# A change to a kernel

A Trainium2 kernel in Tile for eight cores. Each change is traced through the code before it is run; then its result is given, and at the end why.

## The inputs

From the reference program:

~~~python
D_MODEL = 1024
BATCH = 1
SEQ = 256
DEPTH = 2
ATTN_HEADS = 8
HEAD_DIM = 64
ATTN_WIDTH = ATTN_HEADS * HEAD_DIM
CONV_GROUPS = 8
CONV_WIDTH = D_MODEL - ATTN_WIDTH
CONV_KERNEL = 31
MIX_IN = 3 * ATTN_WIDTH + 2 * CONV_WIDTH
ROPE_THETA = 10000.0
MOBA_BLOCK = 256
MOBA_TOPK = 3
MOBA_Q_CHUNK = 32
PEER_HEADS = 8
PEER_NKEYS = 128
PEER_EXPERTS = PEER_NKEYS * PEER_NKEYS
PEER_QDIM = 256
PEER_HALF = PEER_QDIM // 2
PEER_TOPK = 16
PEER_TOK_CHUNK = 128
DEEPNORM_ALPHA = (2 * DEPTH) ** 0.25
DEEPNORM_BETA = (8 * DEPTH) ** -0.25
LN_EPS = 1e-5
kernel_name = "hymba_moba_conformer_peer_deepnorm"
_drawn_inputs = setup_float32
def setup_float32(seed: int = 0) -> dict:
    key = jax.random.key(0)
    ks = jax.random.split(key, 16)
    f32 = jnp.float32
    x = jax.random.normal(ks[0], (BATCH, SEQ, D_MODEL), f32)
    col_scale = jnp.concatenate([
        jnp.ones((2 * ATTN_WIDTH,), f32),
        jnp.full((ATTN_WIDTH,), DEEPNORM_BETA, f32),
        jnp.ones((2 * CONV_WIDTH,), f32)])
    w_in = jax.random.normal(ks[1], (DEPTH, D_MODEL, MIX_IN), f32) * D_MODEL ** -0.5 * col_scale
    conv_w = jax.random.normal(ks[2], (DEPTH, CONV_KERNEL, CONV_WIDTH), f32) * CONV_KERNEL ** -0.5
    conv_b = 0.01 * jax.random.normal(ks[3], (DEPTH, CONV_WIDTH), f32)
    conv_ln_g = 1.0 + 0.01 * jax.random.normal(ks[4], (DEPTH, CONV_WIDTH), f32)
    conv_ln_b = 0.01 * jax.random.normal(ks[5], (DEPTH, CONV_WIDTH), f32)
    w_out = jax.random.normal(ks[6], (DEPTH, D_MODEL, D_MODEL), f32) * D_MODEL ** -0.5 * DEEPNORM_BETA
    ln1_g = 1.0 + 0.01 * jax.random.normal(ks[7], (DEPTH, D_MODEL), f32)
    ln1_b = 0.01 * jax.random.normal(ks[8], (DEPTH, D_MODEL), f32)
    peer_wq = jax.random.normal(ks[9], (DEPTH, D_MODEL, PEER_HEADS * PEER_QDIM), f32) * D_MODEL ** -0.5
    peer_keys = jax.random.normal(ks[10], (DEPTH, PEER_HEADS, 2, PEER_NKEYS, PEER_HALF), f32) * PEER_HALF ** -0.5
    peer_u = jax.random.normal(ks[11], (DEPTH, PEER_EXPERTS, D_MODEL), f32) * D_MODEL ** -0.5
    peer_v = jax.random.normal(ks[12], (DEPTH, PEER_EXPERTS, D_MODEL), f32) * DEEPNORM_BETA
    ln2_g = 1.0 + 0.01 * jax.random.normal(ks[13], (DEPTH, D_MODEL), f32)
    ln2_b = 0.01 * jax.random.normal(ks[14], (DEPTH, D_MODEL), f32)
    return {"x": x, "w_in": w_in, "conv_w": conv_w, "conv_b": conv_b,
            "conv_ln_g": conv_ln_g, "conv_ln_b": conv_ln_b, "w_out": w_out,
            "ln1_g": ln1_g, "ln1_b": ln1_b, "peer_wq": peer_wq, "peer_keys": peer_keys,
            "peer_u": peer_u, "peer_v": peer_v, "ln2_g": ln2_g, "ln2_b": ln2_b}
def setup_float32(seed=0):
    import zlib
    import numpy as np
    out = dict(_drawn_inputs(seed))
    spreads = {}
    factors = {'conv_b': 2.841, 'conv_ln_g': 3.419, 'conv_ln_b': 3.476}
    for name, (base, spread) in spreads.items():
        noise = np.random.default_rng([zlib.crc32(name.encode()), seed]).standard_normal(out[name].shape)
        drawn = base * np.exp(spread * noise) if base else spread * noise
        out[name] = __import__('jax').numpy.asarray(drawn.astype(out[name].dtype))
    for name, factor in factors.items():
        out[name] = (out[name] * factor).astype(out[name].dtype)
    return out
def setup_inputs():
    return {k: jnp.asarray(v).astype(jnp.bfloat16) for k, v in setup_float32(0).items()}
~~~

## The kernel

This version passes the check below. Parts that the changes do not touch are left out, as marked.

~~~python
import contextlib
import numpy as np
import concourse.bass as bass
from concourse import mybir
from concourse.masks import make_causal_mask, make_identity
F32 = mybir.dt.float32
BF16 = mybir.dt.bfloat16
F16 = mybir.dt.float16
I32 = mybir.dt.int32
ALU = mybir.AluOpType
ACTF = mybir.ActivationFunctionType
AX = mybir.AxisListType
P = 128
NC = 8
T = 256
TL = 32
KD = 8
ALPHA = 4.0 ** 0.25
EPS = 1e-5
NEG = -3.0e38
CORES = ("core_a", "core_b", "hbm")
def input_shard_spec():
    return {
        "conv_w": (None, None, CORES),
        "conv_b": (None, CORES),
        "peer_wq": (None, None, CORES),
        "peer_keys": (None, CORES, None, None, None),
        "peer_u": (None, CORES, None),
        "peer_v": (None, CORES, None),
    }
def _rope_tables():
    pos = np.arange(T, dtype=np.float32)
    inv = np.power(np.float32(10000.0), -np.arange(0, 64, 2, dtype=np.float32) / np.float32(64))
    ang = pos[None, :] * inv[:, None]
    c, s = np.cos(ang), np.sin(ang)
    cos = np.concatenate([c, c], 0)
    sin = np.concatenate([-s, s], 0)
    tab = np.zeros((P, 2, T), np.float16)
    tab[:64, 0], tab[64:, 0] = cos * 0.125, cos
    tab[:64, 1], tab[64:, 1] = sin * 0.125, sin
    return tab
def kernel(tc, ins, outs):
    nc = tc.nc
    V, S, G, PE, SP = nc.vector, nc.scalar, nc.gpsimd, nc.tensor, nc.sync
# ... lines 45 to 47 left out
    SYNC = mybir.DependencyInfo(mybir.DependencyClass.Sync, mybir.DependencyReason.DATA)
    es = contextlib.ExitStack()
    with es:
        pool = lambda name, bufs: es.enter_context(tc.sbuf_pool(name=name, bufs=bufs))
        cst = pool("cst", 1)
# ... lines 53 to 58 left out
        ps = es.enter_context(tc.psum_pool(name="ps", bufs=8))
        es.enter_context(tc.manual_schedule())
        cvd = xch.tile([P, 4, TL], F16, name="cvd")
        mxa = xch.tile([P, 4, TL], F16, name="mxa")
        x1d = xch.tile([P, NC, KD, TL], F16, name="x1d")
        tkd = [xch.tile([16, NC, 3, 16], BF16, name=f"tkd{j}") for j in range(2)]
        gd = [xch.tile([P, NC, 16, 16], BF16, name=f"gd{j}") for j in range(2)]
        yd = [xch.tile([P, 1024], BF16, name=f"yd{j}") for j in range(2)]
        xv = x1d[:].rearrange("p r k t -> p (r k t)").rearrange("p (j r k t) -> p j r k t", j=2, r=NC, k=KD)
        xm = x1d[:].rearrange("p r k t -> p (r k t)").rearrange("p (j k t) -> p j k t", j=16, k=KD)
        fin = x1d[:].rearrange("p r k t -> p (r k t)").bitcast(BF16)
        fin = fin.rearrange("p (r c) -> p r c", r=NC)
        wo = wk.tile([P, NC, 1024], BF16, name="wo")
        x_sb = wk.tile([P, 2, 1024], BF16, name="x_sb", tag="gs0")
        SP.dma_start(out=x_sb[:, 0, :], in_=x_in[0, 0:P, :])
        S.dma_start(out=x_sb[:, 1, :], in_=x_in[0, P:2 * P, :])
        S.preload_act_table_set("natural_log_exp_and_others")
        cprm = cst.tile([64, 2, 64], BF16, name="cprm")
        S.dma_start(out=cprm[0:62, 0, :], in_=ins["conv_w"].rearrange("l t c -> (l t) c"))
        S.dma_start(out=cprm[62:64, 0, :], in_=ins["conv_b"][:, :])
        prm = cst.tile([80, P], BF16, name="prm")
        for i, n in enumerate(("conv_ln_g", "conv_ln_b")):
            for l in range(2):
                S.dma_start(out=prm[64 + 8 * i + 4 * l:68 + 8 * i + 4 * l, :].rearrange("q (r p) -> q r p", p=16),
                            in_=ins[n][l].rearrange("(r q p) -> q r p", r=NC, q=4))
        pid = SP.partition_id()
        vpid = V.partition_id()
        def load_win(l):
            w = wk.tile([P, KD, 576], BF16, name="w_in_t")
            src = w_in[l].rearrange("(k p) c -> p k c", p=P)
            def one(j, c0):
                return lambda: SP.dma_start(out=w[:, :, c0:c0 + 64], in_=src[:, :, bass.ds(pid * 64 + 512 * j, 64)])
            return w, [one(j, c0) for j, c0 in ((4, 384), (3, 256), (0, 0), (1, 64), (2, 512))]
        def prep_win(w, part):
            if part == 0:
                V.tensor_copy(out=w[:, :, 448:512], in_=w[:, :, 384:448])
                V.tensor_copy(out=w[:, :, 320:384], in_=w[:, :, 256:320])
                return
            src = w[:, :, 0:128].rearrange("p k (g h d) -> p k g h d", g=2, h=2)
            dst = w[:, :, 128:256].rearrange("p k (g h d) -> p k g h d", g=2, h=2)
            for h in range(2):
                for g in range(2):
                    V.tensor_copy(out=dst[:, :, g, h, :], in_=src[:, :, g, 1 - h, :])
        w0, wl = load_win(0)
# ... lines 103 to 105 left out
        rope = cst.tile([P, 2, T], F16, name="rope")
        SP.dma_start(out=rope[:], in_=rope_d[:])
        LQ = []
        def fill(n, inst=None):
            for i in range(n):
                if not LQ:
                    return
                d = LQ.pop(0)()
                if i == 0 and inst is not None:
                    tc.add_manual_dep(d.ins, inst.ins.name, SYNC, reason="pace the prefetch")
        def q_wo(l):
            t = wo
            def one(h, q):
                return lambda: SP.dma_start(
                    out=t[:, 4 * (1 - h) + q, :],
                    in_=w_out[l, 512 * h:512 * h + 512, :].rearrange("(r q p) d -> q r p d", r=NC, q=4)[q])
            LQ.extend(one(h, q) for h in (1, 0) for q in range(4))
        wq_t, ky_t, us, vs = {}, {}, {0: [], 1: []}, {0: [], 1: []}
        def q_wq(l):
            wq_t[l] = t = wk.tile([P, KD, T], BF16, name="wq")
            ky_t[l] = ky = wk.tile([P, 2, P], BF16, name="ky")
            src = ins["peer_wq"][l].rearrange("(k p) c -> p k c", p=P)
            LQ.append(lambda: SP.dma_start(out=ky[:], in_=ins["peer_keys"][l, 0].rearrange("c k d -> k c d")))
            LQ.append(lambda: SP.dma_start(out=t[:, 0:4], in_=src[:, 0:4]))
            LQ.append(lambda: SP.dma_start(out=t[:, 4:8], in_=src[:, 4:8]))
        def q_u(l, a, b):
            def one(e):
                def f():
                    if l == 0 and e >= 8:
                        t = p_v.tile([P, 1024], BF16, name="vt")
                    else:
                        t = p_unat.tile([P, 1024], BF16, name="un")
                    us[l].append(t)
                    return SP.dma_start(out=t[:], in_=ins["peer_u"][l, e * P:(e + 1) * P, :])
                return f
            LQ.extend(one(e) for e in range(a, b))
        def q_v(l, a=0, b=16):
            def one(e):
                def f():
                    t = p_v.tile([P, 1024], BF16, name="vt")
                    vs[l].append(t)
                    return SP.dma_start(out=t[:], in_=ins["peer_v"][l, e * P:(e + 1) * P, :])
                return f
            LQ.extend(one(e) for e in range(a, b))
# ... lines 150 to 156 left out
        wsrc = cst.tile([P, 256], BF16, name="wsrc")
        V.memset(wsrc[:], 0.0)
        ident = cst.tile([P, P], BF16, name="ident")
        make_identity(nc, ident[:])
        cmask = cst.tile([P, P], BF16, name="cmask")
        make_causal_mask(nc, cmask[:], mask_val=-1e30)
        i2 = cst.tile([P, P], BF16, name="i2")
        G.tensor_copy(out=i2[:], in_=ident[:])
        G.tensor_copy(out=i2[0:64, 64:128], in_=ident[0:64, 0:64])
        G.tensor_copy(out=i2[64:128, 0:64], in_=ident[64:128, 64:128])
        U = wk.tile([P, 30 + T], F16, name="U")
        G.memset(U[:], 0.0)
        cc = es.enter_context(tc.collective(
            replica_groups=[list(range(8))],
            shared_outs=[cvd[:], mxa[:], x1d[:], tkd[0][:], tkd[1][:], gd[0][:], gd[1][:],
                         yd[0][:], yd[1][:]], sems=24))
        cpt = cst.tile([P, 64], F32, name="cpt")
        def build_w2(l):
            w2 = cst.tile([P, 16], BF16, name=f"w2_{l}")
            V.memset(w2[:], 0.0)
            V.tensor_copy(out=w2[0:64, 0:16], in_=cpt[0:64, 31 * l:31 * l + 31:2])
            V.tensor_copy(out=w2[64:128, 0:15], in_=cpt[64:128, 31 * l + 1:31 * l + 31:2])
            return w2
        def diag(eng, D, w2, a, b):
            eng.tensor_tensor(out=D[:, a:b], in0=i2[:].unsqueeze(1).to_broadcast([P, b - a, P]),
                              in1=w2[:, a:b].unsqueeze(2).to_broadcast([P, b - a, P]), op=ALU.mult)
        def warm(n, cols=256):
            if n:
                wt = ps.tile([P, 512], F32, name="wt", tag="ps")
                for _ in range(n):
                    PE.matmul(wt[:, 0:cols], lhsT=ident[:], rhs=wsrc[:, 0:cols], start=True, stop=True)
        xT0 = wk.tile([P, NC, KD, TL], BF16, name="xT0", tag="gs1")
        warm(11)
        V.tensor_copy(out=cprm[:, 1, :], in_=cprm[:, 0, :])
        for k2 in range(4):
            tp = ps.tile([P, 2, T], BF16, name="tpx", tag="ps")
            for kk in range(2):
                k = 2 * k2 + kk
                for a in range(2):
                    PE.transpose(tp[:, kk, a * P:(a + 1) * P], x_sb[:, a, k * P:(k + 1) * P], ident[:])
            f = S.copy if k2 % 2 else V.tensor_copy
            f(out=xT0[:, :, 2 * k2:2 * k2 + 2, :].rearrange("p r k t -> p k r t"),
              in_=tp[:].rearrange("p k (r t) -> p k r t", r=NC))
            if k2 == 0:
                pt2 = ps.tile([P, 512], BF16, name="pt2", tag="ps")
                PE.transpose(pt2[:, 0:64], cprm[:].rearrange("p d c -> p (d c)"), ident[0:64, 0:64])
                V.tensor_copy(out=cpt[:], in_=pt2[:, 0:64])
                w2_0 = build_w2(0)
        D0 = cst.tile([P, 16, P], BF16, name="convD")
        diag(G, D0, w2_0, 0, 10)
        prep_win(w0, 0)
        diag(V, D0, w2_0, 10, 16)
        warm(5)
        ones_d = cst.tile([P, P], BF16, name="ones_d")
        G.memset(ones_d[:], 1.0 / 1024.0)
        ones_c = cst.tile([P, P], BF16, name="ones_c")
        G.memset(ones_c[:], 1.0 / 512.0)
        epst = cst.tile([P, 1], F32, name="epst")
        G.memset(epst[:], EPS)
        onet = cst.tile([P, 1], F32, name="onet")
        G.memset(onet[:], 1.0)
        iota_k = cst.tile([P, P], I32, name="iota_k")
        G.iota(iota_k[:], pattern=[[1, P]], base=0, channel_multiplier=0)
        iota_2 = cst.tile([P, P, 2], BF16, name="iota_2")
        G.iota(iota_2[:], pattern=[[1, P], [0, 2]], base=0, channel_multiplier=0,
               allow_small_or_imprecise_dtypes=True)
        iota_i = cst.tile([P, 16, 16], BF16, name="iota_i")
        G.iota(iota_i[:], pattern=[[1, 16], [0, 16]], base=0, channel_multiplier=0,
               allow_small_or_imprecise_dtypes=True)
        blocks = ((0, 1, 0, 16, 0), (1, 16, 0, 1, 16), (1, 4, 1, 8, 31), (4, 8, 1, 3, 52))
        io = cst.tile([P, 60], I32, name="io")
# ... lines 228 to 230 left out
        selM = cst.tile([P, 16], BF16, name="selM")
        prt = cst.tile([P, 80], F32, name="prt")
        ident_a = cst.tile([P, P], F16, name="ident_a")
        eyem = cst.tile([P, KD, 4], BF16, name="eyem")
        blk = cst.tile([64, 64], F32, name="blk")
        gts = []
        def load_g4():
            g4 = wk.tile([4, 512], BF16, name="g4", tag="wq")
            gts.append(g4)
            for i, n in enumerate(("ln2_g", "ln2_b")):
                d = SP.dma_start(out=g4[:, i * T:(i + 1) * T], in_=ins[n][1].rearrange("(a c) -> a c", c=T))
            return d
        def final_consts():
            G.tensor_scalar(out=ident_a[:], in0=ident[:], scalar1=ALPHA, scalar2=None, op0=ALU.mult)
            G.memset(eyem[:], 0.0)
            for a in range(4):
                G.memset(eyem[:, 2 * a:2 * a + 2, a:a + 1], 1.0)
            tb = wk.tile([64, 16], F32, name="tb")
            V.tensor_reduce(out=tb[:], in_=ident[0:64, 0:64].rearrange("p (t b) -> p t b", b=4), axis=AX.X, op=ALU.add)
            V.tensor_scalar(out=blk[:].rearrange("p (t b) -> p t b", b=4),
                            in0=tb[:].unsqueeze(2).to_broadcast([64, 16, 4]), scalar1=1.0 / 1024.0, scalar2=None, op0=ALU.mult)
            sel4 = wk.tile([4, 16, 4], BF16, name="sel4")
            V.tensor_copy(out=sel4[:], in_=ident[0:4, 0:4].unsqueeze(1).to_broadcast([4, 16, 4]))
            return sel4
        lnp = prt[:, 0:64].rearrange("p (a l k) -> p a l k", a=4, l=2)
        def late_params():
            pt = ps.tile([P, 512], BF16, name="pt", tag="ps")
            PE.transpose(pt[:, 0:80], prm[:], ident[0:80, 0:80])
            V.tensor_copy(out=prt[:], in_=pt[:, 0:80])
            with nc.allow_low_precision("sums of one nonzero term"):
                V.tensor_reduce(out=selM[:], in_=ident[:].rearrange("p (r t) -> p t r", r=NC), axis=AX.X, op=ALU.add)
        res = wk2.tile([P, KD, TL], F32, name="rn")
        def bc_t(ap, n):
            return ap.unsqueeze(1).to_broadcast([ap.shape[0], n, ap.shape[1]])
        def bc_k(ap, n, m=TL):
            return ap.unsqueeze(2).to_broadcast([ap.shape[0], n, m])
        def norm(x, st, g, b, out_t, n, nm, mid=None, m=TL, pl=None):
            pl = pl or wk
            xc = x[1]
            sm = pl.tile([P, m], F32, name="sm" + nm)
            V.tensor_copy(out=sm[:], in_=st[:, 0, :])
            yield
            msq = pl.tile([P, m], F32, name="msq" + nm)
            V.tensor_tensor(out=msq[:], in0=sm[:], in1=sm[:], op=ALU.mult)
            yield
            var = pl.tile([P, m], F32, name="var" + nm)
            V.tensor_tensor(out=var[:], in0=st[:, 1, :], in1=msq[:], op=ALU.subtract)
            lv = pl.tile([P, m], F32, name="lv" + nm)
            S.activation(out=lv[:], in_=var[:], func=ACTF.Ln, bias=epst[:, 0:1])
            rs = pl.tile([P, m], F32, name="rs" + nm)
            S.activation(out=rs[:], in_=lv[:], func=ACTF.Exp, scale=-0.5)
            yield
            V.tensor_tensor(out=xc[:], in0=x[0][:], in1=bc_t(sm[:], n), op=ALU.subtract)
            yield
            V.tensor_tensor(out=xc[:], in0=xc[:], in1=bc_k(g, n, m), op=ALU.mult)
            if mid:
                mid()
            yield
            V.tensor_tensor(out=xc[:], in0=xc[:], in1=bc_t(rs[:], n), op=ALU.mult)
            yield
            return V.tensor_tensor(out=out_t[:], in0=xc[:], in1=bc_k(b, n, m), op=ALU.add)
        def ln_a(h):
            sq = wk2.tile([P, KD, 16], BF16, name="sq")
            S.activation(out=sq[:], in_=h[:], func=ACTF.Square)
            hb = wk2.tile([P, KD, 16], BF16, name="hb")
            V.tensor_copy(out=hb[:], in_=h[:])
            return sq, hb
        def ln_b(sq, hb):
            st = ps.tile([P, 2, 16], F32, name="st", tag="ps")
            for k in range(KD):
                PE.matmul(st[:, 0, :], lhsT=ones_d[:], rhs=hb[:, k, :], start=k == 0, stop=k == KD - 1)
            for k in range(KD):
                PE.matmul(st[:, 1, :], lhsT=ones_d[:], rhs=sq[:, k, :], start=k == 0, stop=k == KD - 1)
            return st
        def ln_c(h, st, l, which, rn, send):
            xb = wk2.tile([P, KD, 16], F16, name="xb")
            x_i = yield from norm((h, h), st, lnp[:, 2 * which, l, :], lnp[:, 2 * which + 1, l, :], xb, KD, "d", m=16, pl=wk2)
            send(xb, x_i)
            G.tensor_tensor(out=rn, in0=h[:], in1=bc_k(lnp[:, 2 * which + 1, l, :], KD, 16), op=ALU.add)
        def run(*gens):
            gens = list(gens)
            while gens:
                for g in list(gens):
                    try:
                        next(g)
                    except StopIteration:
                        gens.remove(g)
        sem_i = [0]
        def exchange(dst, src, load=0, after=None, **kw):
            sem = cc.sems[sem_i[0]]
            sem_i[0] += 1
            inc = cc.remote_dma_broadcast_einops(dst, src, remote_sem=sem, **kw)
            cc.wait_inc(sem, inc, acquire=[dst])
            fill(load, after)
        uTs = {0: [], 1: []}
        pend = []
        def bgE(n=99, mode="AV"):
            for i in range(min(n, len(pend))):
                l, tp = pend.pop(0)
                uT = p_uT.tile([P, KD, P], BF16, name="uT")
                (S.copy if mode[i % len(mode)] == "A" else V.tensor_copy)(out=uT[:], in_=tp[:])
                uTs[l].append(uT)
        done_u = {0: 0, 1: 0}
        def bgT(l, n):
            for _ in range(n):
                e = done_u.get(l, 16)
                if e >= 16:
                    return
                done_u[l] += 1
                while len(us[l]) <= e:
                    fill(1)
                tp = ps.tile([P, KD, P], BF16, name="tpu", tag="ps")
                for k in range(KD):
                    PE.transpose(tp[:, k, :], us[l][e][:, k * P:(k + 1) * P], ident[:])
                pend.append((l, tp))
        wfs = {}
        def fold_t(l):
            wq, ky = wq_t[l], ky_t[l]
            tpk = ps.tile([P, 2, P], BF16, name="tpk", tag="ps")
            for hf in range(2):
                PE.transpose(tpk[:, hf, :], ky[:, hf, :], ident[:])
            tpq = []
            for hf in range(2):
                tp = ps.tile([P, 1024], BF16, name="tpq", tag="ps")
                for k in range(KD):
                    PE.transpose(tp[:, k * P:(k + 1) * P], wq[:, k, hf * P:(hf + 1) * P], ident[:])
                tpq.append(tp)
            return tpk, tpq
        def fold_e(tpk, tpq):
            kyT = wk.tile([P, 2, P], BF16, name="kyT")
            wqT = wk.tile([P, 2, 1024], BF16, name="wqT")
            V.tensor_copy(out=kyT[:], in_=tpk[:])
            S.copy(out=wqT[:, 0, :], in_=tpq[0][:])
            V.tensor_copy(out=wqT[:, 1, :], in_=tpq[1][:])
            return wqT, kyT
        late = []
        def fold_m(l, wqT, kyT, a=0, b=4, eng="AVAV"):
            if a == 0:
                wfs[l] = wk.tile([P, KD, T], F16, name="wf")
            for i in range(a, b):
                fp = ps.tile([P, 2, T], F32, name="fp", tag="ps")
                for kk in range(2):
                    k = 2 * i + kk
                    for hf in range(2):
                        PE.matmul(fp[:, kk, hf * P:(hf + 1) * P], lhsT=wqT[:, hf, k * P:(k + 1) * P],
                                  rhs=kyT[:, hf, :], start=True, stop=True)
                ev = lambda f=(S.copy if eng[i] == "A" else V.tensor_copy), i=i, fp=fp: f(
                    out=wfs[l][:, 2 * i:2 * i + 2, :], in_=fp[:])
                if eng[i] == "L":
                    late.append(ev)
                else:
                    ev()
        pjs = {}
        def proj_j(c0, j):
            if j == 0:
                pjs[c0] = ps.tile([P, T], F32, name="pj", tag="ps")
            o = pjs[c0][:].rearrange("p (r j t) -> p j r t", r=NC, j=2)[:, j]
            for k in range(KD):
                PE.matmul(o, lhsT=w[:, k, c0:c0 + P], rhs=xv[:, j, :, k, :], start=k == 0, stop=k == KD - 1)
        eg = wk.tile([P, T], F32, name="eg")
        def part(ap, j):
            return ap if j is None else ap.rearrange("p (r j t) -> p j r t", r=NC, j=2)[:, j]
        def gate_s(j, g_ps):
            e = part(eg[:], j)
            S.activation(out=e, in_=part(g_ps[:], j), func=ACTF.Exp, scale=-1.0)
            S.activation(out=e, in_=e, func=ACTF.Ln, bias=onet[:, 0:1])
            S.activation(out=e, in_=e, func=ACTF.Exp, scale=-1.0)
        def gate_u(j, a_ps):
            for p0, c0 in ((0, 30), (64, 29)):
                V.tensor_tensor(out=part(U[p0:p0 + 64, c0:c0 + T], j), in0=part(a_ps[p0:p0 + 64, :], j),
                                in1=part(eg[p0:p0 + 64, :], j), op=ALU.mult)
        def relay_j(xk, j):
            V.tensor_copy(out=xk[:].rearrange("p k (r j t) -> p j k r t", r=NC, j=2)[:, j],
                          in_=xv[:, j].rearrange("p r k t -> p k r t"))
        LD = dict(conv=4, attn=9, x1=(0, 11), tk=(5, 4), g=(7, 5), y=(6, 5), x2=(1, 7))
        w, D = w0, D0
        for l in range(2):
            nl = l + 1
            def proj(c0):
                if l:
                    proj_j(c0, 1)
                    return pjs[c0]
                t = ps.tile([P, T], F32, name="pj", tag="ps")
                for k in range(KD):
                    PE.matmul(t[:], lhsT=w[:, k, c0:c0 + P], rhs=xT0[:, :, k, :], start=k == 0, stop=k == KD - 1)
                return t
# ... lines 417 to 419 left out
            if l == 0:
                prep_win(w, 1)
                xk = wk.tile([P, KD, T], BF16, name="xk")
# ... lines 423 to 431 left out
            r1 = wk.tile([P, T], F32, name="r1")
# ... lines 433 to 436 left out
            cv = ps.tile([P, T], F32, name="cv", tag="ps")
            for j in range(16):
                m_cv = PE.matmul(cv[:], lhsT=D[:, j, :], rhs=U[:, 2 * j:2 * j + T], start=j == 0, stop=j == 15)
            r2 = wk.tile([P, T], F32, name="r2")
            V.tensor_tensor(out=r2[:], in0=sw_ps[:], in1=rope[:, 1, :], op=ALU.mult)
            qk = wk.tile([P, T], BF16, name="qk")
            V.tensor_tensor(out=qk[:], in0=r1[:], in1=r2[:], op=ALU.add)
            kk_ = wk.tile([64, T], BF16, name="kk_")
            V.tensor_copy(out=kk_[:], in_=qk[64:128, :])
            bgE(1, "V")
            mixc = wk.tile([64, NC, TL], F16, name="mixc")
# ... lines 448 to 451 left out
            for a in range(2):
                n = P * (a + 1)
                s_ps = ps.tile([P, T], F32, name="s_ps", tag="ps")
                PE.matmul(s_ps[:, 0:n], lhsT=qk[0:64, a * P:(a + 1) * P], rhs=kk_[:, 0:n], start=True, stop=False)
                PE.matmul(s_ps[:, n - P:n], lhsT=ident[:], rhs=cmask[:], start=False, stop=True)
                nmx = wk2.tile([P, 1], F32, name="nmx")
                V.tensor_reduce(out=nmx[:], in_=s_ps[:, 0:n], axis=AX.X, op=ALU.max, negate=True)
                pe_ = wk2.tile([P, T], BF16, name="pe_")
                ssum = wk2.tile([P, 1], F32, name="ssum")
# ... lines 461 to 463 left out
            v_sb = wk.tile([P, 2, 64], BF16, name="v_sb")
            vp = ps.tile([P, 2, 64], F32, name="vps", tag="ps")
# ... lines 466 to 473 left out
            ptps = ps.tile([P, 2, T], BF16, name="ptps", tag="ps")
            pT = wk.tile([P, 2, T], BF16, name="pT", tag="r1")
            for a in range(2):
                n = P * (a + 1)
                rin = wk2.tile([P, 1], F32, name="rin")
# ... lines 479 to 482 left out
                else:
                    csq = wk.tile([P, 4, TL], BF16, name="csq")
                    S.activation(out=csq[:], in_=cvd[:], func=ACTF.Square)
                    st = ps.tile([P, 2, TL], F32, name="stc", tag="ps")
# ... lines 487 to 494 left out
            cn = wk.tile([P, 4, TL], F32, name="cn", tag="r2")
# ... lines 496 to 500 left out
            o_ps = ps.tile([64, T], F32, name="o_ps", tag="ps")
            PE.matmul(o_ps[:, 0:T], lhsT=v_sb[:, 0], rhs=pT[:, 0, :], start=True, stop=False)
            PE.matmul(o_ps[:, P:T], lhsT=v_sb[:, 1], rhs=pT[:, 1, P:T], start=False, stop=True)
            def send_attn():
                mixa = wk.tile([64, NC, TL], F16, name="mixa")
                a_i = V.tensor_copy(out=mixa[:].rearrange("p s t -> p (s t)"), in_=o_ps[:])
                exchange(mxa[:], mixa[:], LD["attn"] if l == 0 else 7, a_i, rearrange="R (q p) S c -> S (R p) q c", sizes=dict(q=4, p=16))
            if l == 0:
                fold = fold_t(0)
            else:
                bgT(1, 3)
            mxc = wk.tile([P, 4, TL], F16, name="mxc")
            run(cnorm)
            ce = wk.tile([P, 4, TL], F32, name="ce")
            S.activation(out=ce[:], in_=cn[:], func=ACTF.Exp, scale=-1.0)
            S.activation(out=ce[:], in_=ce[:], func=ACTF.Ln, bias=onet[:, 0:1])
            S.activation(out=ce[:], in_=ce[:], func=ACTF.Exp, scale=-1.0)
            V.tensor_tensor(out=mxc[:], in0=cn[:], in1=ce[:], op=ALU.mult)
            if l == 0:
                V.tensor_copy(out=res[:], in_=xT0[:, bass.ds(vpid, 1), :, :].rearrange("p o k t -> p (o k) t"))
                fold = fold_e(*fold)
            bgE(3, "AVA")
            if l == 0:
                bgT(0, 1)
            op = ps.tile([P, KD, TL], F32, name="op", tag="ps")
# ... lines 526 to 531 left out
            for j in range(2):
                h = wk2.tile([P, KD, 16], F32, name="h2", tag="sk")
# ... lines 534 to 538 left out
            res = wk2.tile([P, KD, TL], F32, name="rn")
# ... lines 540 to 556 left out
            if l == 0:
                fold_m(0, *fold)
                bgT(0, 3)
                bgE(3, "AVA")
                bgT(0, 3)
                w2_1 = build_w2(1)
                D = cst.tile([P, 16, P], BF16, name="convD")
                diag(G, D, w2_1, 0, 16)
            else:
                bgT(1, 5)
                bgE(mode="VAAAAAAA")
            x1k = wk.tile([P, 2, KD, NC, 16], F16, name="x1k", tag="xk")
            for j in range(2):
# ... lines 570 to 572 left out
            H = wk.tile([P, 16, T], BF16, name="H")
# ... lines 574 to 576 left out
            def hmm(e, j0, n):
                if e % 2 == 0 and j0 == 0:
                    hps.append(ps.tile([P, 2, T], F32, name="hp", tag="ps"))
                hp = hps[e // 2]
                for k in range(KD):
                    PE.matmul(hp[:, e % 2, 128 * j0:128 * (j0 + n)], lhsT=uTs[l][e][:, k, :], rhs=xm[:, 8 * j0:8 * (j0 + n), k, :],
                              start=k == 0, stop=k == KD - 1)
                if e % 2 and j0 + n == 2:
                    gelu_q.append((hp, e - 1))
# ... lines 586 to 600 left out
            def flush_gelu():
                while gelu_q:
                    hp, e = gelu_q.pop(0)
                    S.activation(out=H[:, e:e + 2, :], in_=hp[:], func=ACTF.Gelu)
            sps = []
            for j in range(2):
                for e in range(2):
                    hmm(e, j, 1)
                sp = ps.tile([P, 2, P], F32, name="sp", tag="ps")
# ... lines 610 to 616 left out
            def topk(j):
                sk = wk2.tile([P, 2, P], F32, name="sk")
# ... lines 619 to 622 left out
                M = wk2.tile([P, 2, 16], F32, name="M")
                sk2 = wk2.tile([P, 2, P], F32, name="sk2")
# ... lines 625 to 633 left out
                cb = wk2.tile([P, 60], F32, name="cb")
# ... lines 635 to 643 left out
                ti = wk2.tile([P, 2, 16], I32, name="ti")
                V.tensor_scalar(out=ti[:], in0=M[:].bitcast(I32), scalar1=127, scalar2=None, op0=ALU.bitwise_and)
                tibx = wk2.tile([P, 2, 16, 16], BF16, name="tibx")
                G.tensor_copy(out=tibx[:], in_=ti[:].unsqueeze(3).to_broadcast([P, 2, 16, 16]))
                yield
                B = wk2.tile([P, 16], F32, name="B")
                cb2 = wk2.tile([P, 60], F32, name="cb2")
# ... lines 651 to 653 left out
                nb0 = wk2.tile([P, 1], F32, name="nb0")
# ... lines 655 to 658 left out
                ge = wk2.tile([P, 16], F32, name="ge")
                zs = wk2.tile([P, 1], F32, name="zs")
                S.activation(out=ge[:], in_=B[:], func=ACTF.Exp, bias=nb0[:, 0:1], accum_out=zs[:, 0:1])
                ab = wk2.tile([P, 2, 16], I32, name="ab")
# ... lines 663 to 666 left out
                abb = wk2.tile([P, 2, 16], BF16, name="abb")
                V.tensor_copy(out=abb[:], in_=ab[:])
                yield
                eq = wk2.tile([P, 2, 16, 16], BF16, name="eq")
# ... lines 671 to 674 left out
                rz = wk2.tile([P, 1], F32, name="rz")
                V.reciprocal(out=rz[:], in_=zs[:])
                yield
                tk = wk2.tile([P, 3, 16], BF16, name="tk")
# ... lines 679 to 684 left out
            def gather_a(j):
                tsrc = wk2.tile([16, 3, NC, 16], BF16, name="tsrc")
                r = V.tensor_copy(out=tsrc[:], in_=tkd[j][:].rearrange("p r q k -> p q r k"))
                tq = ps.tile([P, 3, 16], BF16, name="tq", tag="ps")
                for q in range(3):
                    PE.transpose(tq[:, q, :], tsrc[:, q].rearrange("p r k -> p (r k)"), ident[0:16, 0:16])
                tqs.append(tq)
            def gather_b(j):
                qT = wk2.tile([P, 3, 16], BF16, name="qT")
                V.tensor_copy(out=qT[:], in_=tqs[j][:])
                qvs.append(qT[:].rearrange("p q (b t) -> p q b t", t=2))
                gsl.append(wk.tile([P, NC, 16, 16], BF16, name="gs", tag=f"gs{j}"))
            ohs = {}
            def oh_v(j, c, eng=V):
                shp = [P, 4, P, 2]
                io2 = iota_2[:].unsqueeze(1).to_broadcast(shp)
                bq = lambda q: qvs[j][:, q, 4 * c:4 * c + 4, :].unsqueeze(2).to_broadcast(shp)
                ohb = wk2.tile([P, 4, P, 2], BF16, name="ohb")
                oha = wk2.tile([P, 4, P, 2], BF16, name="oha")
                V.tensor_tensor(out=oha[:], in0=io2, in1=bq(0), op=ALU.is_equal)
                V.tensor_tensor(out=ohb[:], in0=io2, in1=bq(1), op=ALU.is_equal)
                eng.tensor_tensor(out=oha[:], in0=oha[:], in1=bq(2), op=ALU.mult)
                ohs[j, c] = oha, ohb
            def oh_p(j, c):
                oha, ohb = ohs[j, c]
                for hf in range(2):
                    gp = ps.tile([P, 4, P], F32, name="gp", tag="ps")
                    for t in range(4):
                        b, u = 2 * hf + t // 2, t % 2
                        PE.matmul(gp[:, t, :], lhsT=ohb[:, b, :, u], rhs=oha[:, b, :, u], start=True, stop=True)
                    t0 = 8 * c + 4 * hf
                    g_i[0] = S.copy(out=gsl[j][:, :, :, t0:t0 + 4].rearrange("p s i t -> p t (s i)"), in_=gp[:])
            def send_g(j):
                exchange(gd[j][:], gsl[j][:], LD["g"][j], g_i[0], rearrange="R p S i t -> S p R i t")
# ... lines 719 to 732 left out
            def run_h(i):
                while e_next[0] < steps[i]:
                    he(e_next[0])
                    e_next[0] += 1
# ... lines 737 to 753 left out
            def gate(j):
                gh = wk.tile([P, 16, P], BF16, name="gh", tag=("wqT", "xk")[j])
                for q in range(4):
                    v = V.tensor_tensor(
                        out=gh[:, 4 * q:4 * q + 4, :].rearrange("p i (r t) -> p i r t", r=NC),
                        in0=H[:, 4 * q:4 * q + 4, 128 * j:128 * j + 128].rearrange("p i (r t) -> p i r t", r=NC),
                        in1=gd[j][:, :, 4 * q:4 * q + 4, :].rearrange("p r i t -> p i r t"), op=ALU.mult)
                ghs.append(gh)
            def g1():
                oh_p(1, 1)
                send_g(1)
                gate(1)
            gate(0)
            y0_hooks = {(0, 2): lambda: oh_p(1, 0), (0, 4): g1}
            def ymm(j, hooks={}):
                gh = ghs[j]
                segs = ((0, 512), (512, 512)) if j == 0 else ((0, 512), (512, 256), (768, 256))
                yp = [ps.tile([P, n], F32, name="yp", tag="ps") for _, n in segs]
                order = [(e, i) for e in range(16) for i in range(2)] if j == 0 else [(e, i) for i in range(3) for e in range(16)]
                ys = wk2.tile([P, 1024], BF16, name="ys")
                for e, i in order:
                    while len(vs[l]) <= e:
                        fill(1)
                    o, n = segs[i]
                    PE.matmul(yp[i][:], lhsT=gh[:, e, :], rhs=vs[l][e][:, o:o + n], start=e == 0, stop=e == 15)
                    if e == 15:
                        y_i = (V.tensor_copy if i == 1 else S.copy)(out=ys[:, o:o + n], in_=yp[i][:])
                    if (i, e) in hooks:
                        hooks[i, e]()
                exchange(yd[j][:], ys[:], LD["y"][j], y_i, rearrange="R (S p) c -> S (R p) c")
            if l == 0:
                res2 = wk2.tile([P, KD, TL], F32, name="rn")
                hs = {}
                def ln2_a(j, after=lambda: None):
                    yr = ps.tile([P, KD, 16], F32, name="yr", tag="ps")
                    for k in range(KD):
                        PE.matmul(yr[:, k, :], lhsT=yd[j][:, k * P:(k + 1) * P], rhs=selM[:], start=True, stop=True)
                    h = wk2.tile([P, KD, 16], F32, name="h2", tag="sk")
                    V.scalar_tensor_tensor(out=h[:], in0=res[:, :, 16 * j:16 * j + 16], scalar=ALPHA, in1=yr[:],
                                           op0=ALU.mult, op1=ALU.add)
                    hs[j] = (h, ln_a(h))
                    after()
                def ln2_b(j, after=None):
                    h, sqhb = hs[j]
                    st = ln_b(*sqhb)
                    if after:
                        after()
                    run(ln_c(h, st, l, 1, res2[:, :, 16 * j:16 * j + 16], lambda xb, x_i: exchange(
                        xv[:, j], xb[:], LD["x2"][j], x_i, repeat="R p k t -> S p R k t")))
                ymm(0, y0_hooks)
                S.preload_act_table_set("natural_log_exp_and_others")
                prep_win(w_n, 0)
                prep_win(w_n, 1)
                ymm(1, {(0, 10): lambda: ln2_a(0), (0, 15): lambda: ln2_b(0)})
                bgT(1, 1)
                fold = fold_t(1)
                bgE(1, "V")
                fold = fold_e(*fold)
                ln2_a(1, lambda: fold_m(1, *fold, 0, 2, "AV"))
                w = w_n
                xk = wk.tile([P, KD, T], F16, name="xk")
                def early():
                    fold_m(1, *fold, 2, 4, "AVAL")
                    for c0 in (384, 256, 0, 128):
                        proj_j(c0, 0)
                    bgT(1, 2)
# ... lines 820 to 825 left out
            else:
                sel4 = final_consts()
                shp = [P, KD, 16, 4]
                selP = p_unat.tile([P, 1024], BF16, name="un")
# ... lines 830 to 833 left out
                for j in range(2):
                    t = p_unat.tile([P, 1024], BF16, name="un")
                    t = t[:, 0:512].bitcast(F16)
                    G.tensor_tensor(out=t.rearrange("p (a t b) -> p a t b", a=KD, b=4),
                                    in0=res[:, :, 16 * j:16 * j + 16].unsqueeze(3).to_broadcast(shp),
                                    in1=eyem[:].unsqueeze(2).to_broadcast(shp), op=ALU.mult)
                    resP.append(t)
                ymm(0, y0_hooks)
                S.preload_act_table_set("natural_log_exp_and_others")
# ... lines 843 to 845 left out
                gp_ = ps.tile([64, 512], F32, name="gbp", tag="ps")
                PE.matmul(gp_[:], lhsT=sel4[:].rearrange("q t b -> q (t b)"), rhs=gts[0][:], start=True, stop=True)
                gbP = wk.tile([64, 512], BF16, name="gbP", tag="r1")
                S.copy(out=gbP[:], in_=gp_[:])
                hTs, fos = [], []
                def res_mm(j):
                    hT = ps.tile([64, T], F32, name="hT", tag="ps")
                    for k in range(KD):
                        c = k % 2 * P
                        PE.matmul(hT[:, c:c + P], lhsT=resP[j][:, 64 * k:64 * k + 64], rhs=ident_a[:], start=k == 0, stop=False)
                    hTs.append(hT)
                def y_mm(j):
                    for a in range(4):
                        PE.matmul(hTs[j][:], lhsT=selP[:, 64 * a:64 * a + 64], rhs=yd[j][:, a * T:(a + 1) * T],
                                  start=False, stop=a == 3)
                    s2 = wk2.tile([64, 2], F32, name="s2")
                    junk = wk2.tile([64, T], F32, name="junk", tag="sk2")
                    S.activation(out=junk[:], in_=hTs[j][:], func=ACTF.Square, accum_out=s2[:, 1:2])
                    return s2
                def red(j, s2):
                    V.tensor_reduce(out=s2[:, 0:1], in_=hTs[j][:], axis=AX.X, op=ALU.add)
                    sf = ps.tile([64, 2], F32, name="sf", tag="ps")
                    PE.matmul(sf[:], lhsT=blk[:], rhs=s2[:], start=True, stop=True)
                    return sf
                def stat(sf):
                    mn = wk2.tile([64, 1], F32, name="mn")
                    V.tensor_copy(out=mn[:], in_=sf[:, 0:1])
                    vr = wk2.tile([64, 1], F32, name="vr")
                    V.scalar_tensor_tensor(out=vr[:], in0=mn[:], scalar=mn[:, 0:1], in1=sf[:, 1:2],
                                           op0=ALU.mult, op1=ALU.subtract)
                    S.activation(out=vr[:], in_=vr[:], func=ACTF.Ln, bias=epst[0:64, 0:1], scale=-1.0)
                    rs = wk2.tile([64, 1], F32, name="rsf")
                    S.activation(out=rs[:], in_=vr[:], func=ACTF.Exp, scale=-0.5)
                    return mn, rs
                def apply_a(j, mn):
                    xn = wk2.tile([64, T], F32, name="xn", tag="sk")
                    V.scalar_tensor_tensor(out=xn[:], in0=hTs[j][:], scalar=mn[:, 0:1], in1=gbP[:, 0:T],
                                           op0=ALU.subtract, op1=ALU.mult)
                    return xn
                def apply_b(j, xn, rs):
                    fo = wk2.tile([64, T], BF16, name="fo", tag="pe_")
                    V.scalar_tensor_tensor(out=fo[:], in0=xn[:], scalar=rs[:, 0:1], in1=gbP[:, T:2 * T],
                                           op0=ALU.mult, op1=ALU.add)
                    exchange(fin[64 * j:64 * j + 64], fo[:], repeat="R p c -> S p R c")
                    (SP, S)[j].dma_start(
                        out=out[0].rearrange("(r j t) (a c) -> j (t a) r c", r=NC, j=2, c=T)[j], in_=fin[64 * j:64 * j + 64])
# ... lines 892 to 904 left out
~~~

## The check

Each version is built for the chip and then run in the instruction-level simulator with its race detector on. The run must end, and the outputs must be finite and agree with the reference within bounds. A version can fail by a data race, a semaphore race, a deadlock, NaN or inf, wrong values, a read of memory that it has not written, or a refusal by the build. The simulator fills memory that was never written with NaN and refuses most reads of bytes that still belong to an earlier tile. Tile gives a tile its slot at its first write; tiles of one tag take their slots in the order in which the code first writes them, while other ready work may be reordered; a deadlock over slots is found when the kernel is built. The race detector takes semaphore waits and drains, with what follows from them, as order. Queue order serves between TensorE's matmuls and transposes, except in the row-tile case below; on another engine it does not order a compute instruction's write after an earlier compute instruction's read, whatever the distance. It also counts as data races, when nothing orders them, two engines on one PSUM bank and 32-partition quadrant, reads included; two matmuls from different row tiles of one tiling mode into one bank and quadrant; and two Pool instructions in which different Q7 cores both read or both write the same 16 partitions, the cores being counted from each operand's start partition. A wait on an engine's compute instruction covers its earlier compute instructions. Most reads of SBUF or PSUM bytes last written under another tensor's name are refused, padding included.

## Change 1, to the kernel above

~~~diff
--- before.py
+++ after.py
@@ -66,13 +66,12 @@
         yd = [xch.tile([P, 1024], BF16, name=f"yd{j}") for j in range(2)]
         xv = x1d[:].rearrange("p r k t -> p (r k t)").rearrange("p (j r k t) -> p j r k t", j=2, r=NC, k=KD)
         xm = x1d[:].rearrange("p r k t -> p (r k t)").rearrange("p (j k t) -> p j k t", j=16, k=KD)
-        fin = x1d[:].rearrange("p r k t -> p (r k t)").bitcast(BF16)
-        fin = fin.rearrange("p (r c) -> p r c", r=NC)
+        fin = gd[0][:].rearrange("p r i t -> p r (i t)")
         wo = wk.tile([P, NC, 1024], BF16, name="wo")
         x_sb = wk.tile([P, 2, 1024], BF16, name="x_sb", tag="gs0")
         SP.dma_start(out=x_sb[:, 0, :], in_=x_in[0, 0:P, :])
         S.dma_start(out=x_sb[:, 1, :], in_=x_in[0, P:2 * P, :])
-        S.preload_act_table_set("natural_log_exp_and_others")
+        S.preload_act_table_set("exp_and_others")
         cprm = cst.tile([64, 2, 64], BF16, name="cprm")
         S.dma_start(out=cprm[0:62, 0, :], in_=ins["conv_w"].rearrange("l t c -> (l t) c"))
         S.dma_start(out=cprm[62:64, 0, :], in_=ins["conv_b"][:, :])
@@ -164,6 +163,12 @@
         G.tensor_copy(out=i2[:], in_=ident[:])
         G.tensor_copy(out=i2[0:64, 64:128], in_=ident[0:64, 0:64])
         G.tensor_copy(out=i2[64:128, 0:64], in_=ident[64:128, 64:128])
+        ones_d = cst.tile([P, P], BF16, name="ones_d")
+        G.memset(ones_d[:], 1.0 / 1024.0)
+        ones_c = cst.tile([P, P], BF16, name="ones_c")
+        G.memset(ones_c[:], 1.0 / 512.0)
+        epst = cst.tile([P, 1], F32, name="epst")
+        G.memset(epst[:], EPS)
         U = wk.tile([P, 30 + T], F16, name="U")
         G.memset(U[:], 0.0)
         cc = es.enter_context(tc.collective(
@@ -174,8 +179,9 @@
         def build_w2(l):
             w2 = cst.tile([P, 16], BF16, name=f"w2_{l}")
             V.memset(w2[:], 0.0)
-            V.tensor_copy(out=w2[0:64, 0:16], in_=cpt[0:64, 31 * l:31 * l + 31:2])
-            V.tensor_copy(out=w2[64:128, 0:15], in_=cpt[64:128, 31 * l + 1:31 * l + 31:2])
+            V.tensor_scalar(out=w2[0:64, 0:16], in0=cpt[0:64, 31 * l:31 * l + 31:2], scalar1=0.5, scalar2=None, op0=ALU.mult)
+            V.tensor_scalar(out=w2[64:128, 0:15], in0=cpt[64:128, 31 * l + 1:31 * l + 31:2], scalar1=0.5, scalar2=None,
+                            op0=ALU.mult)
             return w2
         def diag(eng, D, w2, a, b):
             eng.tensor_tensor(out=D[:, a:b], in0=i2[:].unsqueeze(1).to_broadcast([P, b - a, P]),
@@ -188,33 +194,26 @@
         xT0 = wk.tile([P, NC, KD, TL], BF16, name="xT0", tag="gs1")
         warm(11)
         V.tensor_copy(out=cprm[:, 1, :], in_=cprm[:, 0, :])
-        for k2 in range(4):
-            tp = ps.tile([P, 2, T], BF16, name="tpx", tag="ps")
-            for kk in range(2):
-                k = 2 * k2 + kk
-                for a in range(2):
-                    PE.transpose(tp[:, kk, a * P:(a + 1) * P], x_sb[:, a, k * P:(k + 1) * P], ident[:])
-            f = S.copy if k2 % 2 else V.tensor_copy
-            f(out=xT0[:, :, 2 * k2:2 * k2 + 2, :].rearrange("p r k t -> p k r t"),
-              in_=tp[:].rearrange("p k (r t) -> p k r t", r=NC))
-            if k2 == 0:
+        tpx = [ps.tile([P, 2, T], BF16, name="tpx", tag="ps") for _ in range(4)]
+        for a in range(2):
+            for k in range(KD):
+                PE.transpose(tpx[k // 2][:, k % 2, a * P:(a + 1) * P], x_sb[:, a, k * P:(k + 1) * P], ident[:])
+            if a == 0:
                 pt2 = ps.tile([P, 512], BF16, name="pt2", tag="ps")
                 PE.transpose(pt2[:, 0:64], cprm[:].rearrange("p d c -> p (d c)"), ident[0:64, 0:64])
                 V.tensor_copy(out=cpt[:], in_=pt2[:, 0:64])
                 w2_0 = build_w2(0)
+        for k2 in range(4):
+            (S.copy if k2 % 2 else V.tensor_copy)(
+                out=xT0[:, :, 2 * k2:2 * k2 + 2, :].rearrange("p r k t -> p k r t"),
+                in_=tpx[k2][:].rearrange("p k (r t) -> p k r t", r=NC))
+            if k2 == 0:
+                V.tensor_copy(out=w0[:, :, 448:512], in_=w0[:, :, 384:448])
+        V.tensor_copy(out=w0[:, :, 320:384], in_=w0[:, :, 256:320])
         D0 = cst.tile([P, 16, P], BF16, name="convD")
         diag(G, D0, w2_0, 0, 10)
-        prep_win(w0, 0)
         diag(V, D0, w2_0, 10, 16)
-        warm(5)
-        ones_d = cst.tile([P, P], BF16, name="ones_d")
-        G.memset(ones_d[:], 1.0 / 1024.0)
-        ones_c = cst.tile([P, P], BF16, name="ones_c")
-        G.memset(ones_c[:], 1.0 / 512.0)
-        epst = cst.tile([P, 1], F32, name="epst")
-        G.memset(epst[:], EPS)
-        onet = cst.tile([P, 1], F32, name="onet")
-        G.memset(onet[:], 1.0)
+        warm(3)
         iota_k = cst.tile([P, P], I32, name="iota_k")
         G.iota(iota_k[:], pattern=[[1, P]], base=0, channel_multiplier=0)
         iota_2 = cst.tile([P, P, 2], BF16, name="iota_2")
@@ -256,7 +255,8 @@
         def late_params():
             pt = ps.tile([P, 512], BF16, name="pt", tag="ps")
             PE.transpose(pt[:, 0:80], prm[:], ident[0:80, 0:80])
-            V.tensor_copy(out=prt[:], in_=pt[:, 0:80])
+            V.tensor_copy(out=prt[:, 0:64], in_=pt[:, 0:64])
+            V.tensor_scalar(out=prt[:, 64:80], in0=pt[:, 64:80], scalar1=0.5, scalar2=None, op0=ALU.mult)
             with nc.allow_low_precision("sums of one nonzero term"):
                 V.tensor_reduce(out=selM[:], in_=ident[:].rearrange("p (r t) -> p t r", r=NC), axis=AX.X, op=ALU.add)
         res = wk2.tile([P, KD, TL], F32, name="rn")
@@ -275,10 +275,9 @@
             yield
             var = pl.tile([P, m], F32, name="var" + nm)
             V.tensor_tensor(out=var[:], in0=st[:, 1, :], in1=msq[:], op=ALU.subtract)
-            lv = pl.tile([P, m], F32, name="lv" + nm)
-            S.activation(out=lv[:], in_=var[:], func=ACTF.Ln, bias=epst[:, 0:1])
+            yield
             rs = pl.tile([P, m], F32, name="rs" + nm)
-            S.activation(out=rs[:], in_=lv[:], func=ACTF.Exp, scale=-0.5)
+            G.tensor_scalar(out=rs[:], in0=var[:], scalar1=EPS, scalar2=-0.5, op0=ALU.add, op1=ALU.pow)
             yield
             V.tensor_tensor(out=xc[:], in0=x[0][:], in1=bc_t(sm[:], n), op=ALU.subtract)
             yield
@@ -392,17 +391,15 @@
             return ap if j is None else ap.rearrange("p (r j t) -> p j r t", r=NC, j=2)[:, j]
         def gate_s(j, g_ps):
             e = part(eg[:], j)
-            S.activation(out=e, in_=part(g_ps[:], j), func=ACTF.Exp, scale=-1.0)
-            S.activation(out=e, in_=e, func=ACTF.Ln, bias=onet[:, 0:1])
-            S.activation(out=e, in_=e, func=ACTF.Exp, scale=-1.0)
+            S.activation(out=e, in_=part(g_ps[:], j), func=ACTF.Tanh, scale=0.5)
         def gate_u(j, a_ps):
             for p0, c0 in ((0, 30), (64, 29)):
-                V.tensor_tensor(out=part(U[p0:p0 + 64, c0:c0 + T], j), in0=part(a_ps[p0:p0 + 64, :], j),
-                                in1=part(eg[p0:p0 + 64, :], j), op=ALU.mult)
+                V.scalar_tensor_tensor(out=part(U[p0:p0 + 64, c0:c0 + T], j), in0=part(eg[p0:p0 + 64, :], j), scalar=1.0,
+                                       in1=part(a_ps[p0:p0 + 64, :], j), op0=ALU.add, op1=ALU.mult)
         def relay_j(xk, j):
             V.tensor_copy(out=xk[:].rearrange("p k (r j t) -> p j k r t", r=NC, j=2)[:, j],
                           in_=xv[:, j].rearrange("p r k t -> p k r t"))
-        LD = dict(conv=4, attn=9, x1=(0, 11), tk=(5, 4), g=(7, 5), y=(6, 5), x2=(1, 7))
+        LD = dict(conv=4, attn=8, x1=(0, 12), tk=(5, 4), g=(7, 5), y=(6, 5), x2=(1, 7))
         w, D = w0, D0
         for l in range(2):
             nl = l + 1
@@ -512,10 +509,8 @@
             mxc = wk.tile([P, 4, TL], F16, name="mxc")
             run(cnorm)
             ce = wk.tile([P, 4, TL], F32, name="ce")
-            S.activation(out=ce[:], in_=cn[:], func=ACTF.Exp, scale=-1.0)
-            S.activation(out=ce[:], in_=ce[:], func=ACTF.Ln, bias=onet[:, 0:1])
-            S.activation(out=ce[:], in_=ce[:], func=ACTF.Exp, scale=-1.0)
-            V.tensor_tensor(out=mxc[:], in0=cn[:], in1=ce[:], op=ALU.mult)
+            S.activation(out=ce[:], in_=cn[:], func=ACTF.Tanh)
+            V.scalar_tensor_tensor(out=mxc[:], in0=ce[:], scalar=1.0, in1=cn[:], op0=ALU.add, op1=ALU.mult)
             if l == 0:
                 V.tensor_copy(out=res[:], in_=xT0[:, bass.ds(vpid, 1), :, :].rearrange("p o k t -> p (o k) t"))
                 fold = fold_e(*fold)
@@ -557,7 +552,7 @@
             if l == 0:
                 fold_m(0, *fold)
                 bgT(0, 3)
-                bgE(3, "AVA")
+                bgE(2, "A")
                 bgT(0, 3)
                 w2_1 = build_w2(1)
                 D = cst.tile([P, 16, P], BF16, name="convD")
@@ -801,7 +796,7 @@
                     run(ln_c(h, st, l, 1, res2[:, :, 16 * j:16 * j + 16], lambda xb, x_i: exchange(
                         xv[:, j], xb[:], LD["x2"][j], x_i, repeat="R p k t -> S p R k t")))
                 ymm(0, y0_hooks)
-                S.preload_act_table_set("natural_log_exp_and_others")
+                S.preload_act_table_set("exp_and_others")
                 prep_win(w_n, 0)
                 prep_win(w_n, 1)
                 ymm(1, {(0, 10): lambda: ln2_a(0), (0, 15): lambda: ln2_b(0)})
@@ -839,7 +834,7 @@
                                     in1=eyem[:].unsqueeze(2).to_broadcast(shp), op=ALU.mult)
                     resP.append(t)
                 ymm(0, y0_hooks)
-                S.preload_act_table_set("natural_log_exp_and_others")
+                S.preload_act_table_set("exp_and_others")
                 ymm(1)
                 while not gts:
                     fill(1)
@@ -872,10 +867,9 @@
                     V.tensor_copy(out=mn[:], in_=sf[:, 0:1])
                     vr = wk2.tile([64, 1], F32, name="vr")
                     V.scalar_tensor_tensor(out=vr[:], in0=mn[:], scalar=mn[:, 0:1], in1=sf[:, 1:2],
-                                           op0=ALU.mult, op1=ALU.subtract)
-                    S.activation(out=vr[:], in_=vr[:], func=ACTF.Ln, bias=epst[0:64, 0:1], scale=-1.0)
+                                           op0=ALU.mult, op1=ALU.subtract, reverse1=True)
                     rs = wk2.tile([64, 1], F32, name="rsf")
-                    S.activation(out=rs[:], in_=vr[:], func=ACTF.Exp, scale=-0.5)
+                    G.tensor_scalar(out=rs[:], in0=vr[:], scalar1=EPS, scalar2=-0.5, op0=ALU.add, op1=ALU.pow)
                     return mn, rs
                 def apply_a(j, mn):
                     xn = wk2.tile([64, T], F32, name="xn", tag="sk")
~~~

### Trace

1. The diff, in order.
 - `fin`: was a bf16 view of `x1d`, now `gd[0][:].rearrange("p r i t -> p r (i t)")`.
 - Three `preload_act_table_set` calls change to `exp_and_others`.
 - `ones_d`, `ones_c`, `epst` memsets move earlier on Pool; `onet` goes.
 - `build_w2`: the two copies become multiplies by 0.5.
 - Input transposes: four `tpx` PSUM tiles at once, loop over `a` outside. The `w0` copies of `prep_win(w0, 0)` are written out; `warm(5)` becomes `warm(3)`.
 - `late_params`: `prt[:, 64:80]` is halved.
 - `norm` and `stat`: Ln/Exp become `add` then `pow` on Pool.
 - `gate_s`, `gate_u`, `ce`, `mxc`: sigmoid through tanh.
 - `LD`: attn 9 to 8, x1 second half 11 to 12. One `bgE(3, "AVA")` becomes `bgE(2, "A")`.

2. `fin` shape. `gd[0]` is [128, 8, 16, 16] BF16, so the view is [128, 8, 256]. `fo` is [64, 256], and `repeat="R p c -> S p R c"` fills [64, 8, 256]. Indices fit for j=0 (partitions 0-63) and j=1 (64-127). The tile's name stays `gd0`, it is already in `shared_outs`, and the output DMA reads only bytes that the eight cores sent.

3. Can core C write its final rows into core B's `gd[0]` while B still reads it? B's reader is `gate(0)`: four Vector multiplies, q=0..3, into `gh`. `ymm(0)` multiplies `gh[:, e, :]` for e=0..15, so it needs all four. Its evictions write `ys`, which is sent to every core as `yd[0]`. C forms `fo` only after `y_mm` reads `yd[0]` from `cc.wait_inc(sem, inc, acquire=[dst])`, which counts B's share. The path is B gate, B matmul, B copy, B send, C wait, C `fo`, C send. For j=1, `yd[1]` comes from `ymm(1)`, later still. The layer-1 `gd[0]` arrivals were also waited on before B's `gate(0)`, so two remote writers are ordered too. `g1` touches `gd[1]` only. No race here.

4. The gate's arithmetic. `eg = tanh(0.5 g)`, and `U = (eg + 1) * a = 2 a sigmoid(g)`. The taps in `w2` are 0.5 w, so the convolution gives the old sum. The bias sits in `cpt` columns 62 and 63; for l=1 the slices run 31..61 and 32..61, so neither tap slice nor the scaling touches it. For l=0, `0:31:2` has 16 columns and `1:31:2` has 15, matching the outputs. Halving is exact in bf16. Both layers use `build_w2`.

5. The second gate. SiLU(y) = (y/2)(1 + tanh(y/2)). `mxc = (tanh(cn) + 1) * cn` needs cn = y/2. Rows of `prm` are 64+4l for `conv_ln_g` and 72+4l for `conv_ln_b`, that is 64..79 for both layers. `prt[:, 64:80]` halves exactly those, and `lnp` is `prt[:, 0:64]`, unscaled. `norm` computes (x-mean)·g·rs + b, linear in g and b, so cn is y/2. The values agree, given that the unseen `cnorm` setup takes columns 64..79 for g and b.

6. The reciprocal root. `rs = (var + EPS)^-0.5` equals the earlier exp(-0.5 ln(var + eps)). In `stat`, `vr` was mn² - E[x²] and the activation negated it. With `reverse1=True` the second operation becomes sf - mn², positive variance, so `pow` sees the proper sign. Would Pool touch PSUM, which the Trainium skill's PSUM page forbids? `var` and `vr` are SBUF tiles; Vector reads `st` and `sf`. Pool's operands start at partition 0, and Pool instructions in `ln_c` read other tiles. Vector waits for `rs` through Tile's dependency. `pow` on Pool is an operation the Trainium skill does not speak of; no printed line refuses it.

7. Operand legality on Vector. `gate_u` has in0 `eg` in SBUF and in1 `a_ps` in PSUM: one PSUM tensor input. `apply_a`, with one as well, is unchanged. The halving of `pt[:, 64:80]` reads bf16 from PSUM at byte 128, aligned, and writes F32 to SBUF. All inputs of `gate_u` share start partition p0, 0 or 64.

8. PSUM in the input phase. First writes run `wt`, `tpx` 0, 1, 2, 3, `pt2`, `wt`. Each is at most one bank (`tpx` is 2·256·2 = 1024 bytes), so six banks plus the later `wt` stay within eight. For a=0, k=0..7 writes columns 0..127 of both halves in all four; then a=1 fills 128..255. Do interleaved transposes disturb one another? The skill's PSUM page says 2-byte transposes never accumulate and change only bits beyond their output; with unit step and 128 even columns each element lands in place. The copies read complete tiles. While Vector reads `pt2`, TensorE writes `tpx` in other banks.

9. `w0` copies: 448..511 from 384..447 and 320..383 from 256..319, same as before, after their SP loads by dependency. `prep_win(w, 1)` still handles 128..255 later. Is `onet` read anywhere now? Every printed use (`gate_s`, `ce`) is gone. `epst` is merely unread in printed lines. The moved memsets stand before their first readers.

10. Tables. Remaining printed functions between preloads are Exp, Tanh, Square and Copy; `exp_and_others` has exp and tanh, while Gelu needs its own set as before.

11. `LD`: 9 + 0 + 11 = 20 and 8 + 0 + 12 = 20, so the queue is at the same place after x1. Between attn and x1, one load is later. Could a read precede it? `bgT` has `while len(us[l]) <= e: fill(1)`, which covers `us`. `wo` has eight loads in the same queue; its order lies in lines 150 to 156, left out, so this stays unproved, though conv's 4 plus 8 make 12 against three `wq` loads and eight `wo` loads.

12. `bgE(2, "A")`: one pending `tpu` bank may remain more than before. If pending was 1 after `bgT(0,1)`, then 1+3-2+3 = 5 instead of 4. Next come one `hp` and two `sp` banks: 5+1+2 = 8, which fits eight. Drains after that are in lines 586 to 616 and 719 to 753, left out; slot pressure there cannot be counted.

13. Weighing. No printed line gives a fault; the algebra is consistent in all four halved places. The riskiest new access is the remote write into `gd[0]`, closed by the `yd` wait behind `gate(0)`. Residual doubts are the tighter PSUM slots (deadlock) and the later load. The forecast is that it passes.

Verdict before the run: it passes the check (chance of passing: 76 in 100).

### Result

The version was refused by the build.

~~~text
AssertionError: tensor_scalar on nc.gpsimd: op0=add and op1=pow must each be one of bypass, add, subtract, mult, max, min, is_equal, is_gt, is_ge, is_le, is_lt, the Pool engine's TENSOR_SCALAR op set (neuron-cc: NCC_IXCG966 "Instruction engine check failed (Pool)"; a bit-vector op pair is a Vector-engine-only form there, NCC_IBIR766). not_equal and the bit-vector ops run on nc.vector.tensor_scalar; divide, pow, mod and abs_max on neither engine's tensor_scalar
~~~

## Trying a fix

The message refuses `tensor_scalar` on `nc.gpsimd` with `op0=add` and `op1=pow`: `add` is in Pool's listed set, `pow` is not, and `pow` is on neither engine's `tensor_scalar`. Change 1 wrote that pair for `rs` in `norm`, and again in `stat`, replacing Ln and Exp. Step 6 checked the algebra and Pool's memory access, but let the operation through. Moving the line to Vector would be refused too. A repair must supply (v + EPS)^-0.5 by legal operations. Restoring Ln would work against the move to `exp_and_others`. Vector therefore seeds the root from the fp32 bit pattern, as 1597463007 minus half the bits, and takes two Newton steps with `mult` and `add`. The same helper serves both places.

~~~diff
--- before.py
+++ after.py
@@ -265,4 +265,12 @@
         def bc_k(ap, n, m=TL):
             return ap.unsqueeze(2).to_broadcast([ap.shape[0], n, m])
+        def rroot(y, t, v):
+            V.tensor_scalar(out=v, in0=v, scalar1=EPS, scalar2=None, op0=ALU.add)
+            V.tensor_scalar(out=y.bitcast(I32), in0=v.bitcast(I32), scalar1=-0.5, scalar2=1597463007.0,
+                            op0=ALU.mult, op1=ALU.add)
+            for _ in range(2):
+                V.scalar_tensor_tensor(out=t, in0=v, scalar=-0.5, in1=y, op0=ALU.mult, op1=ALU.mult)
+                V.tensor_tensor(out=t, in0=t, in1=y, op=ALU.mult)
+                V.scalar_tensor_tensor(out=y, in0=t, scalar=1.5, in1=y, op0=ALU.add, op1=ALU.mult)
         def norm(x, st, g, b, out_t, n, nm, mid=None, m=TL, pl=None):
             pl = pl or wk
@@ -278,5 +286,6 @@
             yield
             rs = pl.tile([P, m], F32, name="rs" + nm)
-            G.tensor_scalar(out=rs[:], in0=var[:], scalar1=EPS, scalar2=-0.5, op0=ALU.add, op1=ALU.pow)
+            lv = pl.tile([P, m], F32, name="lv" + nm)
+            rroot(rs[:], lv[:], var[:])
             yield
             V.tensor_tensor(out=xc[:], in0=x[0][:], in1=bc_t(sm[:], n), op=ALU.subtract)
@@ -870,5 +879,6 @@
                                            op0=ALU.mult, op1=ALU.subtract, reverse1=True)
                     rs = wk2.tile([64, 1], F32, name="rsf")
-                    G.tensor_scalar(out=rs[:], in0=vr[:], scalar1=EPS, scalar2=-0.5, op0=ALU.add, op1=ALU.pow)
+                    nt = wk2.tile([64, 1], F32, name="ntf")
+                    rroot(rs[:], nt[:], vr[:])
                     return mn, rs
                 def apply_a(j, mn):
~~~

No `pow` remains. The seed is within about 3.5 percent, and two Newton steps bring the error near 5e-6; rounding the integer through fp32 moves the seed far less than 3.5 percent. New risks are the int32 views used in arithmetic, one small `ntf` tile, and faults that the refusal hid: `reverse1=True` in `stat`, and PSUM slots after `bgE(2, "A")`. `lv` returns to space it had before. These weigh moderately against a pass. Chance of passing: 66 in 100.

The patched version passed the check.

The pass confirms that the refused form was the fault and that the outputs stay within bounds; the patched version was not run on a chip. The patch cures it in both printed places. It gives up the root on Pool: eight Vector instructions, with a root approximated by two Newton steps, replace one Pool instruction. The run tested the helper and both of its calls together, so neither the seed's accuracy nor the need for two steps is proven alone.

## Why change 1 failed

The operation set belongs to the instruction and the engine, and the message is where the rule is stated: a legal first operation does not carry an illegal second one. Before the change these lines were protected because the root was taken on `S`, by an Ln and an Exp activation, which use no `tensor_scalar` at all. The message does not say which of the two added calls tripped it; `norm` is likely, because the layers run `cnorm` and `ln_c` before the final `stat`.

On a chip. The build refuses this version, so no program exists and nothing reaches a chip.

The trace in hindsight. Step 6 went wrong. It saw the operation and closed it with "no printed line refuses it", so the absence of a rule was taken as permission. Step 13 carried this on with "No printed line gives a fault", although the two added lines did, and so its forecast was wrong. The kernel before the change gave a warning: its printed Pool `tensor_scalar` in `final_consts` uses only `mult`, and it takes its inverse roots through Ln and Exp on `S`. No printed line of it used `pow` on any engine. That does not prove the rule, but someone who knows the checker's operation set could name the refusal from the two added lines alone.

Step 12 counted eight PSUM banks after `bgE(2, "A")`, and step 13 kept deadlock as a doubt. The patched version keeps that line and passes, so no deadlock follows from it there. It also keeps `reverse1=True` in `stat`, as step 6 read it, and the final outputs agree with the reference.

To carry over. When a change puts an operation into a `tensor_scalar` on Pool, check both `op0` and `op1` against that instruction's own operation set; `pow` is accepted in a `tensor_scalar` on neither Pool nor Vector, while the patched version forms the root on Vector from `add` and `mult`.
